# A change to a kernel

A Trainium2 kernel in Tile. Each change is traced through the code before it is run; then its result is given, and at the end why.

## The inputs

From the reference program:

~~~python
D_MODEL = 1024
BATCH = 1
SEQ = 256
DEPTH = 1
GRID_W = 64
CTX_LEN = 256
HEAD_DIM = 64
ROPE_THETA = 10000.0
NORM_EPS = 1e-6
Q_BLOCK = 128
DIFF_HEADS = 4
DIFF_V_DIM = 2 * HEAD_DIM
DIFF_WIDTH = DIFF_HEADS * DIFF_V_DIM
GQA_Q_HEADS = 8
GQA_KV_HEADS = 2
GQA_GROUP = GQA_Q_HEADS // GQA_KV_HEADS
GQA_WIDTH = GQA_Q_HEADS * HEAD_DIM
MIX_WIDTH = DIFF_WIDTH + GQA_WIDTH
GQA_KV_WIDTH = GQA_KV_HEADS * HEAD_DIM
IN_COLS = 3 * DIFF_WIDTH + GQA_WIDTH + 2 * GQA_KV_WIDTH
_IN_SPLITS = (DIFF_WIDTH, 2 * DIFF_WIDTH, 3 * DIFF_WIDTH,
              3 * DIFF_WIDTH + GQA_WIDTH, 3 * DIFF_WIDTH + GQA_WIDTH + GQA_KV_WIDTH)
PEER_HEADS = 8
PEER_N_KEYS = 128
PEER_N_EXPERTS = PEER_N_KEYS * PEER_N_KEYS
PEER_QUERY_DIM = 256
PEER_HALF = PEER_QUERY_DIM // 2
PEER_TOPK = 16
PEER_CHUNK = 128
DEPTH_2 = 2
MIX_WIDTH_2 = D_MODEL
FOURIER_WIDTH = MIX_WIDTH_2 // 2
N_HEADS = (MIX_WIDTH_2 - FOURIER_WIDTH) // HEAD_DIM
N_KV_HEADS = 2
KV_GROUP = N_HEADS // N_KV_HEADS
BLOCK = 128
def setup_inputs(seed=0):
    out = dict(first_inputs(seed))
    for name, value in second_inputs(seed + 1).items():
        if name != "x":
            out[name + "_2"] = value
    return out
def setup_inputs(seed=0):
    import zlib
    import numpy as np
    out = dict(_drawn_inputs(seed))
    spreads = {}
    factors = {'norm1_g': 8.0,
     'norm2_g': 8.0,
     'diff_lq1': 8.0,
     'diff_lq2': 3.224,
     'diff_subln_g': 7.713,
     'gqa_q_norm_g': 8.0,
     'gqa_k_norm_g': 8.0,
     'peer_wq': 3.511,
     'peer_subkeys': 3.488,
     'peer_u': 3.946,
     'peer_v': 3.521,
     'norm1_2': 3.694,
     'b_fourier_2': 3.774,
     'q_norm_2': 8.0,
     'k_norm_2': 8.0,
     'sink_2': 8.0,
     'g_fourier_out_2': 6.167,
     'g_attn_out_2': 5.327,
     'norm2_2': 5.524,
     'conv_b_2': 5.462}
    for name, (base, spread) in spreads.items():
        noise = np.random.default_rng([zlib.crc32(name.encode()), seed]).standard_normal(out[name].shape)
        drawn = base * np.exp(spread * noise) if base else spread * noise
        out[name] = __import__('jax').numpy.asarray(drawn.astype(out[name].dtype))
    for name, factor in factors.items():
        out[name] = (out[name] * factor).astype(out[name].dtype)
    return out
~~~

## The kernel

This version passes the check below. Parts that the changes do not touch are left out, as marked.

~~~python
import math
from contextlib import ExitStack
import concourse.bass as bass
import concourse.tile as tile
from concourse import mybir
from concourse._compat import with_exitstack
F32 = mybir.dt.float32
F32R = mybir.dt.float32r
BF16 = mybir.dt.bfloat16
U32 = mybir.dt.uint32
AF = mybir.ActivationFunctionType
OP = mybir.AluOpType
AX = mybir.AxisListType
PSUM = bass.MemoryType.PSUM
D = 1024
T = 256
NL = 2
NFT = 22
EPS = 1e-6
PRIO = 100
NEG = -3.0e38
MASK = -(2.0 ** 127)
COLS = {}
# ... lines 24 to 28 left out
NCOLS = _o
ROWS = {}
# ... lines 31 to 35 left out
NROWS = _o
CONST = {}
# ... lines 38 to 42 left out
NCONST = _o
@with_exitstack
def tile_kernel(ctx: ExitStack, tc: tile.TileContext, x_in, ctx_in, cols_in, rows_in, fin_in, bf_in, const_in,
# ... lines 46 to 48 left out
    ve, sc, te, gp, sy = nc.vector, nc.scalar, nc.tensor, nc.gpsimd, nc.sync
    cp = ctx.enter_context(tc.tile_pool(name="cp", bufs=1))
    sm = ctx.enter_context(tc.tile_pool(name="sm", bufs=4))
    dp = ctx.enter_context(tc.tile_pool(name="dp", bufs=1, space=bass.MemoryType.DRAM))
    RW = "tile"
    pacc = ctx.enter_context(tc.tile_pool(name="pacc", bufs=4, space=PSUM))
    pps = ctx.enter_context(tc.tile_pool(name="pps", bufs=4, space=PSUM))
    def dump(name, ap):
        if name in dbg:
            sy.dma_start(dbg[name], ap)
    cols = cp.tile([128, NCOLS], F32, name="cols")
    cst = cp.tile([128, NCONST], F32, name="cst")
    x_dram = dp.tile([128, 2, D], F32, name="x_dram")
    sy.dma_start(cols[:, 0:72], cols_in[:, 0:72])
    sy.dma_start(cst[:, 0:128], const_in[:, 0:128])
    def col(n, i=0, w=1):
        o, _ = COLS[n]
        return cols[:, o + i:o + i + w]
    def con(n):
        o, w = CONST[n]
        return cst[:, o:o + w]
    ident = con("ident")
    halfneg = cp.tile([128, 16], F32, name="halfneg")
    ve.memset(halfneg, -0.5)
    junk = cp.tile([128, 512], BF16, name="junk")
    cur = {}
    def streams(pool, nraw, nsplit):
        cur["pool"], cur["raw"], cur["split"] = pool, nraw, nsplit
    def load_raw(src, shape=None, tag="raw", bufs=None, q=None):
        raw = cur["pool"].tile([128, 1024], F32, name="raw", tag=tag, bufs=bufs or cur["raw"])
        dst = raw if shape is None else raw.rearrange("p (a b) -> p a b", a=shape)
        (q or sy).dma_start(dst, src)
        return raw
    def split_tiles():
        return [cur["pool"].tile([128, 1024], F32R, name=n, bufs=cur["split"]) for n in ("whi", "wlo")]
    def split(raw, hi=None, lo=None):
        if hi is None:
            hi, lo = split_tiles()
        with tc.high_priority(PRIO):
            sc.activation(hi, raw, AF.Copy)
            ve.tensor_tensor(lo, raw, hi.bitcast(F32), op=OP.subtract)
        return hi, lo
    def load_w(src, shape=None):
        return split(load_raw(src, shape))
    def mm3(ps, whi, wlo, mhi, mlo, start, stop):
        te.matmul(ps, whi, mhi, start=start, stop=False)
        te.matmul(ps, whi, mlo, start=False, stop=False)
        te.matmul(ps, wlo, mhi, start=False, stop=stop)
    def rows_steps(accs, kts, weights, shi, slo, tail=2):
        last = len(kts) - 1
        def part(i, wt, t, n):
            hi, lo = wt
            ns = slice(n * 512, (n + 1) * 512)
            mm3(accs[t, n], shi(kts[i], t), slo(kts[i], t), hi[:, ns], lo[:, ns], i == 0, i == last)
# ... lines 103 to 108 left out
        wts = [(i, weights(kts[i])) for i in range(len(kts) - tail, len(kts))]
        for t in range(2):
            for n in range(2):
# ... lines 112 to 114 left out
    def rows_acc(*args, **kw):
        for _ in rows_steps(*args, **kw):
            pass
    def new_accs():
        return {(t, n): pacc.tile([128, 512], F32, name="acc") for t in range(2) for n in range(2)}
    def rstd_of(ss, n, width):
        ms = sm.tile([128, 16], F32, name="ms")
        r = sm.tile([128, 16], F32, name="rs")
        ve.tensor_scalar(ms[:, :n], ss, 1.0 / width, EPS, op0=OP.mult, op1=OP.add)
        gp.tensor_tensor(r[:, :n], ms[:, :n], halfneg[:, :n], op=OP.pow)
        return r[:, :n]
    def chunk_sq(ss4, x3, t, n):
        sc.activation(junk, x3[:, t, n * 512:(n + 1) * 512], AF.Square, scale=1.0 / 32.0,
                      accum_out=ss4[:, 2 * t + n:2 * t + n + 1])
    def new_ss():
        return sm.tile([128, 4], F32, name="ss4")
    def rstd_halves(ss4):
        ms = sm.tile([128, 16], F32, name="ms")
        r = sm.tile([128, 16], F32, name="rs")
        ve.scalar_tensor_tensor(ms[:, 0:2], ss4[:, 0:4:2], EPS, ss4[:, 1:4:2], op0=OP.add, op1=OP.add)
        gp.tensor_tensor(r[:, :2], ms[:, :2], halfneg[:, :2], op=OP.pow)
        return r[:, :2]
    def diags(r, n):
        dg = sm.tile([128, 4, 128], F32, name="dg", bufs=1)
        for i in range(n):
            ve.tensor_scalar(dg[:, i, :], ident, r[:, i:i + 1], None, op0=OP.mult)
        return dg
    def transpose_split(pool, src, nb, dhi, dlo, scale, shift=None, diag=None):
        for b0 in range(0, nb, 2):
            ps = pps.tile([128, 2, T], F32, name="ps")
# ... lines 145 to 151 left out
            if shift is not None:
                hf = pool.tile([128, 2, T], F32, name="hf", tag="pp", bufs=6)
# ... lines 154 to 172 left out
    def scale_rows(dst, src, r, off, n):
        for c in range(off, off + n, 512):
            ve.tensor_scalar(dst[:, 0, c:c + 512], src[:, 0, c:c + 512], r[:, 0:1], None, op0=OP.mult)
            sc.activation(dst[:, 1, c:c + 512], src[:, 1, c:c + 512], AF.Copy, scale=r[:, 1:2])
    def norm_T(xn, x3, r, dhi, dlo, pool, scale, shift=None):
        scale_rows(xn, x3, r, 0, D)
        transpose_split(pool, lambda t, b: xn[:, t, b * 128:(b + 1) * 128], 8, dhi, dlo, scale, shift)
    def rope(pool, dst, src, tabc, tabs, H, a, half):
        s4 = src.rearrange("p (h a z i) -> p h a z i", h=H, a=a, z=2)
        t2 = pool.tile([128, 512], F32, name="rt2", bufs=1)[:, :H * 64]
        t1 = pool.tile([128, 512], F32, name="rt1", bufs=1)[:, :H * 64]
# ... lines 184 to 193 left out
        ve.tensor_tensor(dst, t13, t23, op=OP.add)
    def gain_tab(pool, gain, tc_, ts_, a, half, name):
        c = pool.tile([128, 2, 64], F32, name=name + "c")
        s = pool.tile([128, 2, 64], F32, name=name + "s")
        ve.tensor_tensor(c, tc_.rearrange("p (t d) -> p t d", t=2), gain.unsqueeze(1).to_broadcast([128, 2, 64]), op=OP.mult)
        for ai in range(a):
            for z in range(2):
                o = (ai * 2 + z) * half
                g = (ai * 2 + 1 - z) * half
                ve.tensor_tensor(s[:, :, o:o + half], ts_.rearrange("p (t d) -> p t d", t=2)[:, :, o:o + half],
                                 gain[:, g:g + half].unsqueeze(1).to_broadcast([128, 2, half]), op=OP.mult)
        return c, s
    def head_rstd(pool, src, H):
        sq = pool.tile([128, 512], F32, name="sq", bufs=1)[:, :H * 64]
        sc.activation(sq, src, AF.Square)
        hs = sm.tile([128, 16], F32, name="hs")
        ve.tensor_reduce(hs[:, :H], sq.rearrange("p (h d) -> p h d", h=H), axis=AX.X, op=OP.add)
        return rstd_of(hs[:, :H], H, 64)
    def scale_heads(dst, src, r, H):
        ve.tensor_tensor(dst, src, r.unsqueeze(2).to_broadcast([128, H, 64]), op=OP.mult)
    def bcast_cols(dst, colap):
        for hh in range(2):
            ps = pps.tile([128, 4, 128], F32, name="ps")
            for b in range(4):
                te.matmul(ps[:, b, :], colap(hh * 4 + b).to_broadcast([128, 128]), ident, start=True, stop=True)
            sc.activation(dst[:, hh * 512:(hh + 1) * 512], ps, AF.Copy)
    modT = cp.tile([128, 48, 2], F32, name="modT")
    a2 = cp.tile([128, 8], F32, name="a2")
    p2s = ExitStack()
    p2 = p2s.enter_context(tc.tile_pool(name="p2", bufs=1, side="right", reuse_waits=RW))
    x1s = ExitStack()
    x_sb = x1s.enter_context(tc.tile_pool(name="x1p", bufs=1, side="right", reuse_waits=RW)).tile([128, 2, D], F32, name="x_sb")
    with ExitStack() as b1:
        stm = b1.enter_context(tc.tile_pool(name="stm", bufs=4))
        streams(b1.enter_context(tc.tile_pool(name="st1", bufs=1)), 3, 2)
        p1 = b1.enter_context(tc.tile_pool(name="p1", bufs=1))
        sT = p1.tile([128, 8, 32], F32, name="sT")
# ... lines 231 to 233 left out
        def mod_load(n, pool, bufs, q):
            mraw[n] = []
            for j in range(4):
                raw = pool.tile([128, 2, 512], F32, name="mraw", bufs=bufs)
                q.dma_start(raw, w_mod[j * 256:(j + 1) * 256, n * 512:(n + 1) * 512].rearrange("(k p) f -> p k f", p=128))
                mraw[n].append(raw)
        def mod_mm(n):
            ps = pps.tile([128, 512], F32, name="ps")
# ... lines 242 to 246 left out
            mr = p1.tile([128, 512], F32, name="mr")
            sc.activation(mr, ps, AF.Copy)
            ps2 = pps.tile([128, 4, 4, 32], F32, name="ps")
            for b in range(4):
                te.transpose(ps2[:, b], mr[:, b * 128:(b + 1) * 128], ident)
            m2 = sm.tile([128, 4, 2], F32, name="m2")
# ... lines 253 to 255 left out
        rows = p1.tile([128, NROWS], F32, name="rows")
        def row(n):
            o, w = ROWS[n]
            return rows[:, o:o + w]
        hhi = p1.tile([128, 8, 2 * T], F32R, name="hhi")
        hlo = p1.tile([128, 8, 2 * T], F32R, name="hlo")
        acol = p1.tile([128, 8, 2], F32, name="acol")
        def project_w(c0, width, j):
            kk = 1024 // width
            return load_w(w_in[j * kk * 128:(j + 1) * kk * 128, c0:c0 + width].rearrange("(k p) f -> p k f", p=128), kk)
        def project_mm(accs, ts, width, j, wt):
            kk = 1024 // width
            hi, lo = wt
            for t in ts:
                for k in range(kk):
                    kt = j * kk + k
                    mm3(accs[t][:, :width], hhi[:, kt, t * 128:(t + 1) * 128], hlo[:, kt, t * 128:(t + 1) * 128],
                        hi[:, k * width:(k + 1) * width], lo[:, k * width:(k + 1) * width], kt == 0, kt == 7)
        def project_part(accs, c0, width, js):
            for j in js:
                project_mm(accs, accs, width, j, project_w(c0, width, j))
        def project(c0, width, tiles, mod=None):
            accs = {t: pacc.tile([128, 512], F32, name="acc") for t in tiles}
            n = width // 128
            project_part(accs, c0, width, range(n // 2))
            if mod is not None:
                mod_next(mod)
            project_part(accs, c0, width, range(n // 2, n))
            return accs
# ... lines 285 to 297 left out
        with tc.tile_pool(name="nt", bufs=1, reuse_waits=RW) as nt:
            c_sb = p2.tile([128, 2, D], F32, name="c_sb", tag="h2hi")
# ... lines 300 to 303 left out
            xT = nt.tile([128, 8, 2 * T], F32, name="xT")
            for r, src in ((0, x_sb), (1, c_sb)):
# ... lines 306 to 310 left out
                for b0 in range(0, 8, 2):
                    ps = pps.tile([128, 2, T], F32, name="ps")
# ... lines 313 to 323 left out
            dk = {t: pacc.tile([128, 512], F32, name="acc") for t in range(4)}
            dq = {t: pps.tile([128, 512], F32, name="ps") for t in range(2)}
# ... lines 326 to 341 left out
        p1b = b1.enter_context(tc.tile_pool(name="p1b", bufs=1, reuse_waits=RW))
        pws = ExitStack()
        p1w = pws.enter_context(tc.tile_pool(name="p1w", bufs=2, reuse_waits=RW))
        lw = p1.tile([128, 64], F32, name="lw")
        lsum = p1.tile([128, 2], F32, name="lsum")
        lam = p1.tile([128, 1], F32, name="lam")
# ... lines 348 to 356 left out
        qs = p1b.tile([128, 8, T], F32R, name="qs")
        khi = p1b.tile([128, 8, 2 * T], F32R, name="khi")
        klo = p1b.tile([128, 8, 2 * T], F32R, name="klo")
        gqs_ = p2.tile([128, 8, T], F32R, name="gqs_", tag="h2lo")
        gkhi = p1b.tile([128, 2, 2 * T], F32R, name="gkhi")
        gklo = p1b.tile([128, 2, 2 * T], F32R, name="gklo")
        vv = p1b.tile([128, 4, 512], F32, name="vv")
        gv = p1b.tile([128, 4, 128], F32, name="gv")
        def put_q(dst, src, t):
            for h in range(0, 8, 4):
                ps = pps.tile([128, 4, 128], F32, name="ps")
                for i in range(4):
                    te.transpose(ps[:, i, :], src(h + i), ident)
                o = dst[:, h:h + 4, t * 128:(t + 1) * 128]
                sc.activation(o, ps, AF.Copy, scale=0.125)
                ve.scalar_tensor_tensor(o[64:128], ps[64:128], 0.125, o[64:128].bitcast(F32), op0=OP.mult, op1=OP.subtract)
        def put_k(hi, lo, ps):
            sc.activation(hi, ps, AF.Copy)
            ve.tensor_tensor(lo, ps, hi.bitcast(F32), op=OP.subtract)
        def key_slot(t):
            return t + 2 if t < 2 else t - 2
        mod_load(4, stm, 4, sy)
        def mod_next(n):
            mod_mm(n)
            if n < 11:
                mod_load(n + 1, stm, 4, gp)
        mod_next(4)
        for t in range(4):
            q = p1w.tile([128, 8, 2, 64], F32, name="prot")
            if t < 2:
                raw = p1w.tile([128, 512], F32, name="praw")
# ... lines 388 to 393 left out
            for h in range(0, 8, 4):
                ps = pps.tile([128, 4, 128], F32, name="ps")
# ... lines 396 to 400 left out
        for t in range(2):
            raw = p1w.tile([128, 512], F32, name="praw")
            sc.activation(raw, dq[t], AF.Copy)
            q = p1w.tile([128, 8, 2, 64], F32, name="prot")
# ... lines 405 to 408 left out
        psk = [pps.tile([128, 4, 128], F32, name="ps") for w in range(2)]
        for t in range(4):
            raw = p1w.tile([128, 128], F32, name="pkraw")
# ... lines 412 to 414 left out
            k1 = p1w.tile([128, 2, 64], F32, name="pk1")
# ... lines 416 to 420 left out
            k2 = p1w.tile([128, 2, 2, 64], F32, name="pk2")
# ... lines 422 to 428 left out
        for t in range(2):
            raw = p1w.tile([128, 512], F32, name="praw")
            sc.activation(raw, accs[t], AF.Copy)
            r = head_rstd(p1w, raw, 8)
            q = p1w.tile([128, 8, 2, 64], F32, name="prot")
            q = q.rearrange("p h z d -> p (h z d)")[:, 0:512].rearrange("p (h d) -> p h d", h=8)
            rope(p1w, q, raw, gqc[:, t, :], gqs[:, t, :], 8, 2, 16)
            q2 = p1w.tile([128, 4, 2, 2, 64], F32, name="prot2", bufs=1)
# ... lines 437 to 442 left out
        def dv_steps():
            accs = {t: pacc.tile([128, 512], F32, name="acc") for t in range(4)}
            for j in range(4):
                wt = project_w(1024, 512, j)
                for t in range(4):
                    project_mm(accs, (t,), 512, j, wt)
                    yield
            for t in range(4):
                sc.activation(vv[:, key_slot(t), :], accs[t], AF.Copy)
        o_cat = p2.tile([128, 2, 512], F32, name="o_cat", tag="h2hi")
        oh = hhi[:, :, 0:T]
        ol = hlo[:, :, 0:T]
        pa = b1.enter_context(tc.tile_pool(name="pa", bufs=2, reuse_waits=RW))
        def softmax_p(q, khi_, klo_):
            ps = pps.tile([128, 512], F32, name="ps")
            te.matmul(ps, q, khi_, start=True, stop=False)
            te.matmul(ps, q, klo_, start=False, stop=True)
            m = sm.tile([128, 1], F32, name="mx")
            ve.tensor_reduce(m, ps, axis=AX.X, op=OP.max, negate=True)
            p = pa.tile([128, 512], F32, name="pp", bufs=6)
            s = sm.tile([128, 1], F32, name="sm")
            sc.activation(p, ps, AF.Exp, bias=m, accum_out=s)
            r = sm.tile([128, 1], F32, name="rc", bufs=16)
            ve.reciprocal(r, s)
            return p, r
        def p_transpose(p, i, pool):
            ps = pool.tile([128, 4, 128], F32, name="acc" if pool is pacc else "ps")
            for k in range(4):
                te.transpose(ps[:, k, :], p[:, k * 128:(k + 1) * 128], ident)
            pt = pa.tile([128, 4, 128], F32, name="pt", bufs=4)
            if i % 2:
                sc.activation(pt, ps, AF.Copy)
            else:
                ve.tensor_copy(pt, ps)
            return pt
        od, og = {}, {}
        def unit_scores(kind, t, h):
            if kind == 0:
                pr = [softmax_p(qs[:, 2 * h + i, t * 128:(t + 1) * 128], khi[:, 2 * h + i, :], klo[:, 2 * h + i, :])
                      for i in range(2)]
                c2 = sm.tile([128, 1], F32, name="c2")
# ... lines 484 to 495 left out
        def unit_transposes(kind, t, h, ps_):
            return [p_transpose(p, 1 if kind == 0 else w, pps if kind else pacc) for w, p in enumerate(ps_)]
        def unit_values(kind, t, h, pts):
            if kind == 0:
                if h == 0:
                    od[t] = pps.tile([128, 4, 128], F32, name="ps")
                for k in range(4):
                    te.matmul(od[t][:, h, :], pts[0][:, k, :], vv[:, k, h * 128:(h + 1) * 128], start=(k == 0), stop=(k == 3))
                if h == 0:
                    od[t, "ss"] = sm.tile([128, 16], F32, name="hs")
# ... lines 506 to 511 left out
            if h == 0:
                og[t] = pps.tile([128, 4, 128], F32, name="ps")
# ... lines 514 to 519 left out
        def transposed(t):
            ps = pps.tile([128, 4, 128], F32, name="ps")
            for h in range(4):
                te.transpose(ps[:, h, :], o_cat[:, t, h * 128:(h + 1) * 128], ident)
            h = oh[:, 4:8, t * 128:(t + 1) * 128]
            sc.activation(h, ps, AF.Copy, scale=s08)
            ve.scalar_tensor_tensor(ol[:, 4:8, t * 128:(t + 1) * 128], ps, s08, h.bitcast(F32), op0=OP.mult, op1=OP.subtract)
        s08 = p1.tile([128, 1], F32, name="s08")
# ... lines 528 to 533 left out
        for i in range(len(units) + 2):
            if i in (11, 15):
                transposed((i - 11) // 4)
            if i == 12:
                g1b = pa.tile([128, D], F32, name="g1b", bufs=1)
                bcast_cols(g1b, lambda b: modT[:, 16 + b, 0:1])
                def gated(kt):
                    raw = load_raw(w_out[kt * 128:(kt + 1) * 128, :])
                    gp.tensor_tensor(raw, raw, g1b, op=OP.mult)
                    return split(raw)
# ... lines 544 to 559 left out
        wh0 = p1b.tile([128, 4, 1024], F32R, name="wh0", tag="khi")
        wl0 = p1b.tile([128, 4, 1024], F32R, name="wl0", tag="klo")
        for g in range(3):
            raw = stm.tile([128, 2, 512], F32, name="mraw").rearrange("p a b -> p (a b)")
# ... lines 564 to 574 left out
        h2hi = p2.tile([128, 8, T], F32R, name="h2hi")
        h2lo = p2.tile([128, 8, T], F32R, name="h2lo")
        xn = p1b.tile([128, 2, D], F32, name="xn", tag="qs")
        norm_T(xn, x_sb, rstd_halves(ss_x), h2hi, h2lo, pa, lambda b: a2[:, b:b + 1], lambda b: modT[:, 24 + b, 0:1])
        def wstat_first(wts, mhi, mlo, ps):
            for k0 in range(0, 8, 2):
                for (hi, lo), o in zip(wts, ps):
                    for k in (k0, k0 + 1):
                        mm3(o, hi[:, k * 128:(k + 1) * 128], lo[:, k * 128:(k + 1) * 128], mhi[:, k, :], mlo[:, k, :], k == 0, k == 7)
        qps = {}
        for g in range(3):
            qps[g] = pacc.tile([128, T], F32, name="acc")
        wstat_first([(wh0[:, g, :], wl0[:, g, :]) for g in range(3)], h2hi, h2lo, [qps[g] for g in range(3)])
    IA = 88
    stB = ctx.enter_context(tc.tile_pool(name="stB", bufs=1, reuse_waits=RW))
    streams(stB, 3, 3)
    with ExitStack() as b2:
        pA = b2.enter_context(tc.tile_pool(name="pA", bufs=1, reuse_waits=RW))
        A0 = pA.tile([128, IA, T], F32, name="A0")
        idx = p2.tile([128, 3, T], F32, name="idx")
        x1s.close()
        def wstat(src, mhi, mlo, ps):
            hi, lo = load_w(src)
            for k in range(8):
                mm3(ps, hi[:, k * 128:(k + 1) * 128], lo[:, k * 128:(k + 1) * 128], mhi[:, k, :], mlo[:, k, :], k == 0, k == 7)
        rt = ExitStack()
        pr = rt.enter_context(tc.tile_pool(name="pr", bufs=1, reuse_waits=RW))
        qp = pr.tile([128, 16, T], F32, name="qp")
        skT = pr.tile([128, 16, 128], F32, name="skT")
# ... lines 604 to 607 left out
        def routing():
            for t in range(2):
                s = pr.tile([128, 16, 128], F32, name="s")
                for g in range(4):
                    ps = pps.tile([128, 4, 128], F32, name="ps")
# ... lines 613 to 616 left out
                sv = pr.tile([128, 16, 16], F32, name="sv")
                si = pr.tile([128, 16, 16], U32, name="si")
# ... lines 619 to 633 left out
                sif = pr.tile([128, 8, 2, 16], F32, name="sif")
                ve.tensor_copy(sif.rearrange("p h z k -> p (h z k)"), si.rearrange("p h k -> p (h k)"))
                yield 0.3
                cand = pr.tile([128, 8, 16, 16], F32, name="cand")
# ... lines 638 to 643 left out
                bv = pr.tile([128, 8, 16], F32, name="bv")
                bp = pr.tile([128, 8, 16], U32, name="bp")
# ... lines 646 to 660 left out
                w = pr.tile([128, 8, 16], F32, name="w")
                ve.tensor_tensor(w, bv, bv[:, :, 0:1].to_broadcast([128, 8, 16]), op=OP.subtract)
                sc.activation(w, w, AF.Exp)
                ws = sm.tile([128, 8], F32, name="ws")
# ... lines 665 to 668 left out
                pos = pr.tile([128, 2, 128], U32, name="pos")
# ... lines 670 to 672 left out
                posf = pr.tile([128, 2, 128], F32, name="posf")
                ve.tensor_copy(posf, pos)
                yield 0.6
                ij = pr.tile([128, 2, 128], F32, name="ij")
# ... lines 677 to 688 left out
                ps = pps.tile([128, 4, 128], F32, name="ps")
# ... lines 690 to 695 left out
        POB = 3
        state = {"A1": None, "tau": 0, "icur": 0}
        def Asl(i0, i1, t0, t1):
            if i1 <= IA:
                return [(A0[:, i0:i1, t0:t1], 0, i1 - i0)]
            if i0 >= IA:
                return [(state["A1"][:, i0 - IA:i1 - IA, t0:t1], 0, i1 - i0)]
            return [(A0[:, i0:IA, t0:t1], 0, IA - i0), (state["A1"][:, 0:i1 - IA, t0:t1], IA - i0, i1 - i0)]
        po = []
        def gbuild():
            iota = con("iota")
            for g in range(T // 4):
                ts = slice(4 * g, 4 * g + 4)
                J = po[0].tile([128, 4, 128], F32, name="J")
                I = po[0].tile([128, 4, 128], F32, name="I")
# ... lines 711 to 718 left out
        def g_mm():
            while built:
                g, J, I = built.pop(0)
                ps = pps.tile([128, 4, 128], F32, name="ps")
                for k in range(4):
                    te.matmul(ps[:, k, :], J[:, k, :], I[:, k, :], start=True, stop=True)
                gps.append((g, ps))
        def g_out(done):
            while done:
                g, ps = done.pop(0)
                pv = ps.rearrange("p t i -> p i t")
                ic = state["icur"]
                if ic < 128:
                    for ap, a, b in Asl(ic, 128, 4 * g, 4 * g + 4):
                        sc.activation(ap, pv[:, ic + a:ic + b, :], AF.Copy)
                if ic:
                    for ap, a, b in Asl(0, ic, 4 * g, 4 * g + 4):
                        ve.tensor_tensor(ap, ap, pv[:, a:b, :], op=OP.mult)
                state["tau"] = 4 * g + 4
        def bg():
            yield from routing()
            rt.close()
            pA1 = ph2.enter_context(tc.tile_pool(name="pA1", bufs=1, reuse_waits=RW))
            state["A1"] = pA1.tile([128, 128 - IA, T], F32, name="A1")
            po.append(ph3.enter_context(tc.tile_pool(name="po", bufs=POB, reuse_waits=RW)))
            yield from gbuild()
# ... lines 745 to 747 left out
        seq = [(wq, g) for g in range(3, 16)] + [(u_in, i) for i in range(128)]
        raws, wts = {}, {}
        RATE = 1.4
        GY = 1.2
        debt = 0.0
        alive = True
        def ld(n):
            if n < len(seq):
                raws[n] = load_raw(seq[n][0][seq[n][1]])
        def sp_hi(n):
            if n < len(seq):
                wts[n] = split_tiles()
                sc.activation(wts[n][0], raws[n], AF.Copy)
        def sp_lo(n):
            if n < len(seq):
                ve.tensor_tensor(wts[n][1], raws.pop(n), wts[n][0].bitcast(F32), op=OP.subtract)
# ... lines 764 to 776 left out
        with tc.manual_schedule():
# ... lines 778 to 783 left out
            for n, (src, i) in enumerate(seq):
# ... lines 785 to 796 left out
                if src is wq:
                    ps = pacc.tile([128, T], F32, name="acc")
                    o = ps
                else:
                    if i % 2 == 0:
                        ps = pacc.tile([128, 2, T], F32, name="acc")
# ... lines 803 to 830 left out
        def kv_src(l, j):
            return wqkv2[l, j * 512:(j + 1) * 512, 512:768].rearrange("(k p) f -> p k f", p=128), 4
        xp2 = ctx.enter_context(tc.tile_pool(name="x2p", bufs=1, side="right", reuse_waits=RW))
        x_sb = xp2.tile([128, 2, D], F32, name="x_sb2")
        wsp = {}
        def w_split(i):
            p, k = divmod(i, 2)
            if p not in wsp:
                (wt, _, _), = Asl(2 * p, 2 * p + 2, 0, T)
                whi = wsp["pool"].tile([128, 2, T], F32R, name="gwhi", bufs=2)
                wlo = wsp["pool"].tile([128, 2, T], F32R, name="gwlo", bufs=2)
                sc.activation(whi, wt, AF.Copy)
                ve.tensor_tensor(wlo, wt, whi.bitcast(F32), op=OP.subtract)
                pool = wsp["pool"]
                wsp.clear()
                wsp.update({"pool": pool, p: (whi, wlo)})
            return wsp[p][0][:, k], wsp[p][1][:, k]
# ... lines 848 to 851 left out
        wsp["pool"] = ph2.enter_context(tc.tile_pool(name="pgw", bufs=1, reuse_waits=RW))
# ... lines 853 to 856 left out
        pd = ctx.enter_context(tc.tile_pool(name="pd", bufs=1, side="right", reuse_waits=RW))
        mhi = pd.tile([128, 4, 512], F32R, name="mhi")
        mlo = pd.tile([128, 4, 512], F32R, name="mlo")
        chi = pd.tile([128, 3, 2, 256], F32R, name="chi")
        clo = pd.tile([128, 3, 2, 256], F32R, name="clo")
        def dft_steps():
            for j in range(2):
                raw = pd.tile([128, 1024], F32, name="draw")
# ... lines 865 to 870 left out
            raw = pd.tile([128, 1024], F32, name="draw")
# ... lines 872 to 884 left out
        with tc.tile_pool(name="p3", bufs=1, reuse_waits=RW) as p3:
            wsp["pool"] = p3
            x1 = p3.tile([128, 2, D], F32, name="x1")
            sy.dma_start(x1, x_dram)
            gbf = p3.tile([128, D], F32, name="gbf")
            gp.dma_start(gbf, fin_in.partition_broadcast(128))
            gb = p3.tile([128, D], F32, name="g2b")
            def gate_steps():
                bcast_cols(gb, lambda b: modT[:, 40 + b, 0:1])
                yield
                for t in range(2):
                    ve.tensor_tensor(x_sb[:, t, :], x1[:, t, :], gbf, op=OP.mult)
                    yield
                ve.tensor_tensor(gbf, gbf, gb, op=OP.mult)
                yield
# ... lines 900 to 907 left out
            for y, g_ in ((x_sb, gbf), (x1, gb)):
                for t in range(2):
                    for n in range(2):
                        tmp = p3.tile([128, 512], F32, name="gtmp", bufs=2)
# ... lines 912 to 918 left out
            rfin = sm.tile([128, 2], F32, name="rfin", bufs=1)
            r = rstd_halves(ss_x)
            ve.tensor_copy(rfin, r)
            r2 = sm.tile([128, 2], F32, name="r2")
            rx = sm.tile([128, 2], F32, name="rx")
# ... lines 924 to 929 left out
    with ExitStack() as b3:
        pb = b3.enter_context(tc.tile_pool(name="pb", bufs=1, reuse_waits=RW))
        rows = pb.tile([128, NROWS], F32, name="rows2")
        gp.dma_start(rows, rows_in.partition_broadcast(128))
        bfb = pb.tile([128, NL * 512], F32, name="bfb")
        gp.dma_start(bfb, bf_in.partition_broadcast(128))
        def row2(n, i, w):
            o, _ = ROWS[n]
            return rows[:, o + i:o + i + w]
        qz = pb.tile([128, 4, 2, T], F32, name="qz2")
        gp.memset(qz[0:64, :, 1, :], 0.0)
        gp.memset(qz[64:128, :, 0, :], 0.0)
        identr = pb.tile([128, 128], F32R, name="identr")
        maskr = pb.tile([128, 2, 128], F32R, name="maskr")
        sc.activation(identr, ident, AF.Copy)
        sc.activation(maskr, con("mask").rearrange("p (t k) -> p t k", t=2), AF.Copy)
        for l in range(NL):
            pat = ExitStack()
            pw = pat.enter_context(tc.tile_pool(name=f"pw{l}", bufs=2, side="right", reuse_waits=RW))
            hhi = pb.tile([128, 8, T], F32R, name="hhi", tag="h3hi")
            hlo = pb.tile([128, 8, T], F32R, name="hlo", tag="h3lo")
# ... lines 951 to 961 left out
            y_cat = pb.tile([128, 2, D], F32, name="y_cat", tag="big")
            qc, qs = gain_tab(pw, row2("qn2", l * 64, 64), con("rope_b_c"), con("rope_b_s"), 1, 32, "q2")
            kc, ks_ = gain_tab(pw, row2("kn2", l * 64, 64), con("rope_b_c"), con("rope_b_s"), 1, 32, "k2")
            def project2(c0, width, wts=None):
                kk = 1024 // width
                accs = [pacc.tile([128, 512], F32, name="acc") for t in range(2)]
                for j in range(8 // kk):
                    hi, lo = wts[j] if wts else load_w(
                        wqkv2[l, j * kk * 128:(j + 1) * kk * 128, c0:c0 + width].rearrange("(k p) f -> p k f", p=128), kk)
                    for t in range(2):
                        for k in range(kk):
                            kt = j * kk + k
                            mm3(accs[t][:, :width], hhi[:, kt, t * 128:(t + 1) * 128], hlo[:, kt, t * 128:(t + 1) * 128],
                                hi[:, k * width:(k + 1) * width], lo[:, k * width:(k + 1) * width], kt == 0, kt == 7)
                return accs
            accs = project2(512, 256, kvw)
            kT2 = pb.tile([128, T], F32, name="kT2")
            v2 = pb.tile([128, 2, 128], F32, name="v2")
            psk = pps.tile([128, 4, 128], F32, name="ps")
            for t in range(2):
                raw = pw.tile([128, 128], F32, name="pkraw")
# ... lines 983 to 985 left out
                k1 = pw.tile([128, 2, 64], F32, name="pk1")
                rope(pw, k1, raw, kc[:, t, :], ks_[:, t, :], 2, 1, 32)
                k2 = pw.tile([128, 2, 64], F32, name="pk2")
# ... lines 989 to 992 left out
            for t in range(2):
                raw = pw.tile([128, 512], F32, name="praw")
                sc.activation(raw, accs[t], AF.Copy, scale=rx[:, t:t + 1])
                r = head_rstd(pw, raw, 8)
                q = pw.tile([128, 8, 64], F32, name="prot")
                rope(pw, q, raw, qc[:, t, :], qs[:, t, :], 8, 1, 32)
                q2 = pw.tile([128, 4, 2, 64], F32, name="prot2")
                ve.tensor_tensor(q2.rearrange("p j w d -> p w j d"), q.rearrange("p (w j) d -> p w j d", w=2),
                                 r.rearrange("p (w j) -> p w j", w=2).unsqueeze(3).to_broadcast([128, 2, 4, 64]), op=OP.mult)
                ps = pps.tile([128, 4, 128], F32, name="ps")
# ... lines 1003 to 1007 left out
            nsnk = sm.tile([128, 8], F32, name="nsnk", bufs=1)
            ve.tensor_scalar(nsnk, snk, -1.0, None, op0=OP.mult)
            def split_ps(ps, h, lw_):
                sc.activation(h, ps, AF.Copy)
                ve.tensor_tensor(lw_, ps, h.bitcast(F32), op=OP.subtract)
            def scores(t):
                p = pw.tile([128, 4, 2, T], F32, name="smk")
                nm = sm.tile([128, 4, 2], F32, name="nm")
                s8 = sm.tile([128, 4, 2], F32, name="s8")
                jw = lambda z: z.rearrange("p (w j) -> p j w", w=2)
                for j in range(4):
                    ps = pps.tile([128, 2, T], F32, name="ps")
# ... lines 1020 to 1028 left out
                es = sm.tile([128, 4, 2], F32, name="es")
# ... lines 1030 to 1034 left out
            def values(t, p, s8):
                ogs = [pacc.tile([128, 4, 128], F32, name="acc") for w in range(2)]
                for j in range(4):
                    ps = pps.tile([128, 2, 2, 128], F32, name="ps")
# ... lines 1039 to 1041 left out
                    pt = pw.tile([128, 2, 2, 128], F32, name="pt", bufs=3)
# ... lines 1043 to 1052 left out
            def mix_part(z):
                ss = sm.tile([128, 2], F32, name="ssm")
                for t in range(2):
                    sc.activation(junk, y_cat[:, t, z * 512:(z + 1) * 512], AF.Square, accum_out=ss[:, t:t + 1])
                scale_rows(y_cat, y_cat, rstd_of(ss, 2, 512), z * 512, 512)
                gain = col("gao" if z else "gfo", l * 4, 4)
                transpose_split(pw, lambda t, b: y_cat[:, t, (4 * z + b) * 128:(4 * z + b + 1) * 128], 4,
                                hmhi[:, 4 * z:4 * z + 4, :], hmlo[:, 4 * z:4 * z + 4, :],
                                lambda b: gain[:, b:b + 1])
            uhi = pb.tile([128, 4, T], F32R, name="uhi", tag="ufhi")
            ulo = pb.tile([128, 4, T], F32R, name="ulo", tag="uflo")
            for g in range(2):
                ps = pacc.tile([128, 2, T], F32, name="acc")
# ... lines 1066 to 1069 left out
            rhi = pb.tile([128, 2, 640], F32R, name="rhi")
            rlo = pb.tile([128, 2, 640], F32R, name="rlo")
            for s in range(2):
                ps = pacc.tile([128, 512], F32, name="acc")
                for k in range(4):
                    mm3(ps, uhi[:, k, s * 128:(s + 1) * 128], ulo[:, k, s * 128:(s + 1) * 128], mhi[:, k, :], mlo[:, k, :], k == 0, k == 3)
                rf = pw.tile([128, 640], F32, name="rf")
# ... lines 1077 to 1084 left out
            fhi = pb.tile([128, 4, T], F32R, name="fhi", tag="ufhi")
            flo = pb.tile([128, 4, T], F32R, name="flo", tag="uflo")
            plan = (((0, 0), (256, 2)), ((128, 0), (384, 2)), ((512, 0), (256, 1)), ((128, 0), (384, 1)))
            for g in range(2):
                ps = pacc.tile([128, 2, T], F32, name="acc")
# ... lines 1090 to 1098 left out
            hmhi = pb.tile([128, 8, T], F32R, name="hmhi", tag="h3hi")
            hmlo = pb.tile([128, 8, T], F32R, name="hmlo", tag="h3lo")
            mix_part(1)
            accs = [pacc.tile([128, 512], F32, name="acc") for t in range(2)]
# ... lines 1103 to 1113 left out
            def add_x(accs):
                ss = new_ss()
                for t in range(2):
                    for n in range(2):
                        xs = x_sb[:, t, n * 512:(n + 1) * 512]
                        ve.tensor_tensor(xs, accs[t, n], xs, op=OP.add)
                        chunk_sq(ss, x_sb, t, n)
                return ss
# ... lines 1122 to 1126 left out
            hhi = pb.tile([128, 8, T], F32R, name="hhi", tag="h3hi")
            hlo = pb.tile([128, 8, T], F32R, name="hlo", tag="h3lo")
# ... lines 1129 to 1132 left out
            accs = {(t, n): pacc.tile([128, 512], F32, name="acc") for t in range(2) for n in range(2)}
            pff = pat.enter_context(tc.tile_pool(name=f"pff{l}", bufs=3, side="right", reuse_waits=RW))
            LAG = 3
# ... lines 1136 to 1139 left out
            N = len(seq)
            if l + 1 < NL:
                seq += [(3, j) for j in range(2)]
            raws, wts, ys, gs, late = {}, {}, {}, {}, []
            def ld(n):
                if n < len(seq):
                    z, f = seq[n]
                    streams(*((stB, 3, 3) if n % 5 < 3 or n >= N else (pff, 2, 1)))
                    if z == 3:
                        raws[n] = load_raw(*kv_src(l + 1, f))
                    else:
                        raws[n] = load_raw(wup2[l, f + z * NFT] if z < 2 else wdn2[l, f * 128:(f + 1) * 128, :])
            def sp(n):
                if n < len(seq):
                    streams(*((stB, 3, 3) if n % 4 < 3 or n >= N else (pff, 2, 1)))
                    wts[n] = split(raws.pop(n))
            def down(f, t, n_, wt):
                ghi, glo = gs[f]
                hi, lo = wt
                mm3(accs[t, n_], ghi[:, t * 128:(t + 1) * 128], glo[:, t * 128:(t + 1) * 128],
                    hi[:, n_ * 512:(n_ + 1) * 512], lo[:, n_ * 512:(n_ + 1) * 512], f == 0, f == NFT - 1)
            with tc.manual_schedule():
                for n in range(5):
                    ld(n)
                for n in range(4):
                    sp(n)
                ups = {n: pps.tile([128, T], F32, name="ps") for n in range(3)}
# ... lines 1167 to 1172 left out
                psr = pps.tile([128, T], F32, name="ps")
                for t in range(2):
                    te.matmul(psr[:, t * 128:(t + 1) * 128], r2x[:, t:t + 1].to_broadcast([128, 128]), ident, start=True, stop=True)
                rrow = pff.tile([128, T], F32, name="rrow", bufs=1)
                sc.activation(rrow, psr, AF.Copy)
                for n, (z, f) in enumerate(seq[:N]):
                    ld(n + 5)
                    if n:
                        sp(n + 3)
                    while late:
                        lf, y = late.pop()
                        ghi = pff.tile([128, T], F32R, name="ghi", bufs=4)
                        glo = pff.tile([128, T], F32R, name="glo", bufs=4)
                        sc.activation(ghi, y, AF.Copy)
                        ve.tensor_tensor(glo, y, ghi.bitcast(F32), op=OP.subtract)
                        gs[lf] = (ghi, glo)
                    if z == 2:
                        if f < NFT - 2:
                            wt = wts.pop(n)
                            for t in range(2):
                                for n_ in range(2):
                                    down(f, t, n_, wt)
                        elif f == NFT - 1:
                            for t in range(2):
                                for n_ in range(2):
                                    for f_ in (f - 1, f):
                                        down(f_, t, n_, wts[n - f + f_])
                        continue
                    hi, lo = wts.pop(n)
                    ps = ups.pop(n) if n in ups else pps.tile([128, T], F32, name="ps")
                    for k in range(0 if n < 3 else 8):
                        mm3(ps, hi[:, k * 128:(k + 1) * 128], lo[:, k * 128:(k + 1) * 128], hhi[:, k, :], hlo[:, k, :], k == 0, k == 7)
                    ft = f + z * NFT
                    u = pff.tile([128, T], F32, name=f"cu{z}", bufs=2)
                    y = pff.tile([128, T], F32, name=f"cy{z}")
                    cw = [col("conv_w", (l * 44 + ft) * 3 + i) for i in range(3)]
                    ve.tensor_tensor(u, ps, rrow, op=OP.mult)
                    sc.activation(y, u, AF.Identity, bias=col("conv_b", l * 44 + ft), scale=cw[1])
                    ve.scalar_tensor_tensor(y[:, 1:T], u[:, 0:T - 1], cw[0], y[:, 1:T], op0=OP.mult, op1=OP.add)
                    ve.scalar_tensor_tensor(y[:, 0:T - 1], u[:, 1:T], cw[2], y[:, 0:T - 1], op0=OP.mult, op1=OP.add)
                    ys[z] = y
                    if z == 0:
                        sc.activation(y, y, AF.Silu)
                        continue
                    ve.tensor_tensor(ys[1], ys[0], ys[1], op=OP.mult)
                    late.append((f, ys[1]))
                for n in range(N, len(seq)):
                    if n not in wts:
                        if n not in raws:
                            ld(n)
                        sp(n)
            kvw = [wts.pop(n) for n in range(N, len(seq))]
            for t in range(2):
                for n in range(2):
# ... lines 1227 to 1241 left out
    def put(n, a):
        o, w = CONST[n]
        c[:, o:o + w] = a.reshape(128, w)
    put("ident", np.eye(128, dtype=np.float32))
    put("iota", np.broadcast_to(np.arange(128, dtype=np.float32), (128, 128)))
    def rope_tab(angs):
        cc, ss = [], []
        for a in angs:
            cc += [np.cos(a), np.cos(a)]
            ss += [-np.sin(a), np.sin(a)]
        f = lambda z: np.concatenate(z, 1).astype(np.float32).reshape(2, 128, 64).transpose(1, 0, 2)
        return f(cc), f(ss)
# ... lines 1254 to 1303 left out
def kernel(**inputs):
# ... lines 1305 to 1310 left out
    for name, a in pack(inputs).items():
        arrays[f"in_{name}_dram"] = a
        args.append(nc.dram_tensor(f"in_{name}_dram", a.shape, mybir.dt.from_np(a.dtype), kind="ExternalInput").ap())
    args.append(nc.dram_tensor("out_0_dram", (T, D), F32, kind="ExternalOutput").ap())
# ... lines 1315 to 1319 left out
~~~

## The check

Each version is built for the chip and then run in the instruction-level simulator with its race detector on. The run must end, and the outputs must be finite and agree with the reference within bounds. A version can fail by a data race, a semaphore race, a deadlock, NaN or inf, wrong values, a read of memory that it has not written, or a refusal by the build. The simulator fills memory that was never written with NaN and refuses most reads of bytes that still belong to an earlier tile. Tile gives a tile its slot at its first write; tiles of one tag take their slots in the order in which the code first writes them, while other ready work may be reordered; a deadlock over slots is found when the kernel is built.

## Change 1, to the kernel above

~~~diff
--- before.py
+++ after.py
@@ -1132,7 +1132,7 @@
             pat.close()
             accs = {(t, n): pacc.tile([128, 512], F32, name="acc") for t in range(2) for n in range(2)}
             pff = pat.enter_context(tc.tile_pool(name=f"pff{l}", bufs=3, side="right", reuse_waits=RW))
-            LAG = 3
+            LAG = 2
             seq = []
             for f in range(NFT):
                 seq += [(0, f), (1, f)] + ([(2, f - LAG)] if f >= LAG else [])
@@ -1149,10 +1149,17 @@
                         raws[n] = load_raw(*kv_src(l + 1, f))
                     else:
                         raws[n] = load_raw(wup2[l, f + z * NFT] if z < 2 else wdn2[l, f * 128:(f + 1) * 128, :])
-            def sp(n):
+            def sp_hi(n):
                 if n < len(seq):
                     streams(*((stB, 3, 3) if n % 4 < 3 or n >= N else (pff, 2, 1)))
-                    wts[n] = split(raws.pop(n))
+                    wts[n] = split_tiles()
+                    sc.activation(wts[n][0], raws[n], AF.Copy)
+            def sp_lo(n):
+                if n < len(seq):
+                    ve.tensor_tensor(wts[n][1], raws.pop(n), wts[n][0].bitcast(F32), op=OP.subtract)
+            def sp(n):
+                sp_hi(n)
+                sp_lo(n)
             def down(f, t, n_, wt):
                 ghi, glo = gs[f]
                 hi, lo = wt
@@ -1175,17 +1182,18 @@
                     te.matmul(psr[:, t * 128:(t + 1) * 128], r2x[:, t:t + 1].to_broadcast([128, 128]), ident, start=True, stop=True)
                 rrow = pff.tile([128, T], F32, name="rrow", bufs=1)
                 sc.activation(rrow, psr, AF.Copy)
-                for n, (z, f) in enumerate(seq[:N]):
+                ev = None
+                for n in range(N + 1):
                     ld(n + 5)
                     if n:
-                        sp(n + 3)
-                    while late:
-                        lf, y = late.pop()
-                        ghi = pff.tile([128, T], F32R, name="ghi", bufs=4)
-                        glo = pff.tile([128, T], F32R, name="glo", bufs=4)
-                        sc.activation(ghi, y, AF.Copy)
-                        ve.tensor_tensor(glo, y, ghi.bitcast(F32), op=OP.subtract)
-                        gs[lf] = (ghi, glo)
+                        sp_hi(n + 3)
+                    if ev:
+                        ez, ef, eps_ = ev
+                        u = pff.tile([128, T], F32, name=f"cu{ez}", bufs=2)
+                        ve.tensor_tensor(u, eps_, rrow, op=OP.mult)
+                    if n:
+                        sp_lo(n + 3)
+                    z, f = seq[n] if n < N else (9, 0)
                     if z == 2:
                         if f < NFT - 2:
                             wt = wts.pop(n)
@@ -1197,25 +1205,32 @@
                                 for n_ in range(2):
                                     for f_ in (f - 1, f):
                                         down(f_, t, n_, wts[n - f + f_])
-                        continue
-                    hi, lo = wts.pop(n)
-                    ps = ups.pop(n) if n in ups else pps.tile([128, T], F32, name="ps")
-                    for k in range(0 if n < 3 else 8):
-                        mm3(ps, hi[:, k * 128:(k + 1) * 128], lo[:, k * 128:(k + 1) * 128], hhi[:, k, :], hlo[:, k, :], k == 0, k == 7)
-                    ft = f + z * NFT
-                    u = pff.tile([128, T], F32, name=f"cu{z}", bufs=2)
-                    y = pff.tile([128, T], F32, name=f"cy{z}")
-                    cw = [col("conv_w", (l * 44 + ft) * 3 + i) for i in range(3)]
-                    ve.tensor_tensor(u, ps, rrow, op=OP.mult)
-                    sc.activation(y, u, AF.Identity, bias=col("conv_b", l * 44 + ft), scale=cw[1])
-                    ve.scalar_tensor_tensor(y[:, 1:T], u[:, 0:T - 1], cw[0], y[:, 1:T], op0=OP.mult, op1=OP.add)
-                    ve.scalar_tensor_tensor(y[:, 0:T - 1], u[:, 1:T], cw[2], y[:, 0:T - 1], op0=OP.mult, op1=OP.add)
-                    ys[z] = y
-                    if z == 0:
-                        sc.activation(y, y, AF.Silu)
-                        continue
-                    ve.tensor_tensor(ys[1], ys[0], ys[1], op=OP.mult)
-                    late.append((f, ys[1]))
+                    elif z < 2:
+                        hi, lo = wts.pop(n)
+                        ps = ups.pop(n) if n in ups else pps.tile([128, T], F32, name="ps")
+                        for k in range(0 if n < 3 else 8):
+                            mm3(ps, hi[:, k * 128:(k + 1) * 128], lo[:, k * 128:(k + 1) * 128], hhi[:, k, :], hlo[:, k, :], k == 0, k == 7)
+                    while late:
+                        lf, y = late.pop()
+                        ghi = pff.tile([128, T], F32R, name="ghi", bufs=4)
+                        glo = pff.tile([128, T], F32R, name="glo", bufs=4)
+                        sc.activation(ghi, y, AF.Copy)
+                        ve.tensor_tensor(glo, y, ghi.bitcast(F32), op=OP.subtract)
+                        gs[lf] = (ghi, glo)
+                    if ev:
+                        ft = ef + ez * NFT
+                        y = pff.tile([128, T], F32, name=f"cy{ez}")
+                        cw = [col("conv_w", (l * 44 + ft) * 3 + i) for i in range(3)]
+                        sc.activation(y, u, AF.Identity, bias=col("conv_b", l * 44 + ft), scale=cw[1])
+                        ve.scalar_tensor_tensor(y[:, 1:T], u[:, 0:T - 1], cw[0], y[:, 1:T], op0=OP.mult, op1=OP.add)
+                        ve.scalar_tensor_tensor(y[:, 0:T - 1], u[:, 1:T], cw[2], y[:, 0:T - 1], op0=OP.mult, op1=OP.add)
+                        ys[ez] = y
+                        if ez == 0:
+                            sc.activation(y, y, AF.Silu)
+                        else:
+                            ve.tensor_tensor(ys[1], ys[0], ys[1], op=OP.mult)
+                            late.append((ef, ys[1]))
+                    ev = (z, f, ps) if z < 2 else None
                 for n in range(N, len(seq)):
                     if n not in wts:
                         if n not in raws:
~~~

### Trace

1. The hunks in order.
- `LAG = 3` becomes 2. The order of `seq` changes; its length does not.
- `sp` is cut into `sp_hi` (ScalarE, tag `whi`) and `sp_lo` (VectorE, tag `wlo`). Both use `stB` with 3 slots or `pff` with 1.
- The loop runs `range(N + 1)`. An up-projection's PSUM tile is carried in `ev`, and `u` is written one trip later, between `sp_hi(n + 3)` and `sp_lo(n + 3)`.
- The `late` block (`ghi`, `glo`) moves from ahead of the matmuls to behind them, and so behind `sp_hi` and `sp_lo` of its trip.
- The conv, Silu and gate work on `cy{z}` runs for `ev` at the end of the next trip.

2. `seq` by numbers. f = 0 and 1 give indices 0 to 3. For f >= 2 the entries (0,f), (1,f), (2,f-2) sit at 4+3(f-2) and the two places after it. f = 21 gives 61, 62, 63, with (2,19) at 63. One line of the tail is left out; the old kernel needs the remaining downs from it, and the branch `elif f == NFT - 1` reads `wts[n - f + f_]`, so the last two downs are adjacent. With LAG 2 those are (2,20) at 64 and (2,21) at 65. N is 66 in both versions. For l = 0, `seq += [(3, j) for j in range(2)]` adds 66 and 67.

3. Is `gs[f]` set before `down` reads it? (1,f) at index m sets `ev`; trip m+1 makes `ys[1]` and appends to `late`; trip m+2 writes `ghi` and `glo`. For f = 0, m = 1 and `gs[0]` is set in trip 3, while down(0) is in trip 6. In the middle, f = 10 has m = 29, `gs` set in trip 31, and down at 36. For f = 21, m = 62, append in trip 63, `gs[21]` in trip 64, and down in trip 65. As Python names, each exists in time.

4. PSUM under the late evacuation. `pps` has 4 slots, taken at the start by `ups` 0 to 2 and `psr`. Trip 3 writes a fresh `ps`, which can take the slot of `psr`; that is read by `sc.activation(rrow, psr, AF.Copy)` ahead of the loop. Trip 4 can take that of `ups[0]`, read by `ve.tensor_tensor(u, eps_, rrow, op=OP.mult)` in trip 1. Later at most two tiles are live. This closes with the read of `u` one trip after its matmuls.

5. `pff` tags. `cu{z}` has 2 slots, and each `u` is finished in its own trip. `cy0` and `cy1` have 3; `ys[1]` lives until the `late` block of the next trip. `ghi` and `glo` have 4; in trip 64 the live ones are 20 and 21, since 19 had its down in trip 63. No pressure.

6. Trip N: `z, f = (9, 0)`; `ev` was consumed in trip 63 and is None after it; `late` was emptied in trip 64. The extra trip emits nothing: `ld(71)` and `sp_hi(69)` are past `len(seq)`.

7. Split slots in the steady state. Tiles with `n % 4 < 3` go to `stB`, the fourth to `pff`. Tile 4 goes into tile 0's slot and is written in trip 1, after tile 0's matmuls. Tile 7 takes the `pff` slot of tile 3, written in trip 4 after trip 3's matmuls. In general `sp_hi(n + 3)` waits for tile n-1, whose matmuls precede it. The wait is on PE work whose inputs are already issued.

8. Do the last splits follow the same pattern? `n >= N` sends both 66 and 67 to `stB`, although 67 % 4 is 3. The `stB` order at the end is 60, 61, 62, 64, 65, 66, 67; 63 is in `pff`. With 3 slots, 64 takes 60's, 65 takes 61's, 66 takes 62's, and 67 must wait for 64, the earliest of 64, 65, 66. Tile 64 is (2,20): `if f < NFT - 2` is 20 < 20, false, and `elif f == NFT - 1` is false, so trip 64 issues no matmul. Its readers are the `down(f_, t, n_, wts[n - f + f_])` calls of trip 65. So `whi` of 67, written by `sp_hi(67)` in trip 64, cannot get its slot before trip 65's downs finish. Tile 65 is no way out: it is read by the same downs. Tile 66 stays for `kvw`.

9. Is that wait harmless, as it was before the change? Before, (1,21) stood at 61 and its `ghi`, `glo` were issued in trip 62. `sp(67)` came in trip 64 and waited for trip 65's matmuls, but all their operands came from earlier ScalarE and VectorE instructions. PE ran ahead and freed the slot.

10. After the change, ScalarE order in trip 64 is: `sc.activation(wts[n][0], raws[n], AF.Copy)` for 67, then `sc.activation(ghi, y, AF.Copy)` for f = 21. VectorE order is: `sp_lo(67)`, then `glo` for 21. The downs of trip 65 include f_ = 21 and read `ghi` and `glo` of 21. The chain is: `sp_hi(67)` waits for slot 64; slot 64 waits for the downs of trip 65; those wait for `ghi` of 21; that stands behind `sp_hi(67)` on ScalarE. The Trainium skill states that ScalarE and VectorE queues are strict FIFO, so nothing behind overtakes. The loop is inside `tc.manual_schedule()`, so the written order is what these queues get.

11. Could the tile 64 downs alone free it? Down calls alternate f_ = 20 and 21 inside each (t, n_), so the last use of tile 64, at t = 1, n_ = 1, stands behind downs of f_ = 21 on PE. The skill states that MATMULs start in program order, so the f = 20 ones cannot all go first. The cycle stands.

12. Other places: raws. 67's raw goes to `stB` after 62, 65, 66 and needs raw 62, read by `sp_lo(62)` in trip 59, before `ld(67)` in trip 62. Closed. For l = 1 `seq` ends at 65, so there is no 67; the cycle is in l = 0 only, which is always built.

13. Weighing: data flow, PSUM and gate slots hold. The one fault is the slot cycle in trip 64 of l = 0, independent of data. It would only be avoided if the scheduler moved the `ghi` copy ahead of the blocked split inside the manual schedule. The forecast is a deadlock over `whi` slots, found when the kernel is built.

Verdict before the run: it deadlocks (chance of passing: 7 in 100).

### Result

The version deadlocked.

~~~text
DeadlockException: Deadlock detected!
Tile whi_14097 (needed by I-14099, InstActivation from kernel.py::1156) is waiting for a slot of tag 'whi' (without tag= or offset=, a tile's tag is its name) of pool 'stB' (bufs=3); all of that tag's slots are held by whi_14003, whi_14038, whi_14074.
Tile raw_14330 (needed by I-14331, InstDMACopy from kernel.py::80) is waiting for a slot of tag 'raw' (without tag= or offset=, a tile's tag is its name) of pool 'stB' (bufs=3); all of that tag's slots are held by raw_14036, raw_14294, raw_14312.
If the tiles on a line above must be live at the same time, raise bufs= for their tag or give some of them another tag.
  line 1330, in kernel: with _tile.TileContext(nc) as tc:
~~~

## Trying a fix

Steps 8 to 11 of the trace found this fault: `whi_14097` is the split of entry 67, refused at `sc.activation` in `sp_hi`; `whi_14003`, `whi_14038` and `whi_14074` are entries 64, 65 and 66. `raw_14330` waits downstream, behind `raw_14036`, entry 67's unsplit load. The printed loop behind trip N can split 67.

~~~diff
--- before.py
+++ after.py
@@ -1186,5 +1186,5 @@
                 for n in range(N + 1):
                     ld(n + 5)
-                    if n:
+                    if 0 < n < N - 2:
                         sp_hi(n + 3)
                     if ev:
@@ -1192,5 +1192,5 @@
                         u = pff.tile([128, T], F32, name=f"cu{ez}", bufs=2)
                         ve.tensor_tensor(u, eps_, rrow, op=OP.mult)
-                    if n:
+                    if 0 < n < N - 2:
                         sp_lo(n + 3)
                     z, f = seq[n] if n < N else (9, 0)
~~~

Trip 64 now issues `ghi` and `glo` of f = 21 with no blocked split ahead, so the downs of trip 65 run and free tile 64. Entry 67 has its raw but no `wts`, so `for n in range(N, len(seq))` calls `sp(67)` once, still after 66. For l = 1 no split is lost, since 65 is done in trip 62. The remaining risk is a second fault that the build had not reached, in the delayed evacuation or the next layer; it weighs little. Chance of passing: 88 in 100.

The patched version passed the check.

The run confirms that, with the split of entry 67 left to the loop behind trip N, the build ends and the check passes; the patched version was not run on a chip. The patch cures the fault. It gives up no overlap: in either order the split of entry 67 needs the slot of entry 64, which is free only after the downs of trip 65, and trips 65 and 66 issue no ScalarE or VectorE work ahead of it. That `raw_14036` is entry 67's load is likely, from the spacing of the ids, and was stated as fact. The printed code shows no second place to mend.

## Why change 1 failed

A tile that waits for a slot must not stand, on an in-order queue, ahead of an instruction that the slot's last reader needs. The Trainium skill gives the ScalarE and VectorE queues as strict FIFO, and `tc.manual_schedule()` keeps the written order.

Before the change the same slots and the same shared last trip of downs were safe, because `ghi` of f = 21 was issued ahead of the copy of 67. `LAG = 2` and the carry in `ev` together put it behind.

On a chip. The build stops while the instructions are being ordered, so no program exists and nothing reaches a chip.

The trace in hindsight. The forecast of a deadlock was right, and steps 8 to 10 decided it. Step 1 reads as if moving the `late` block had put it behind the splits of its trip; it stood behind `sp(n + 3)` before the change too. Step 8 leaves out that `sp_lo(64)` also reads `whi` of 64, in trip 61, which does not hold the slot. Step 2 placed the two last downs across a left-out line, supported by `wts[n - f + f_]`. Step 13's doubt, whether the scheduler would move the `ghi` copy ahead, is settled: it did not. The raw wait in the message was not forecast, but likely follows from the same block. The patched version, which only moves the split of 67 behind the last trips, bears the cause out.

To carry over. When a loop with a fixed order delays a producer or shortens its lag, walk every trip whose slots or readers differ from the steady state, the last ones included: a tile waiting for a slot must not stand, on an in-order engine queue, ahead of an instruction that the slot's last reader needs.
